# A change to a kernel

A Trainium2 kernel in Tile for eight cores. Each change is traced through the code before it is run; then its result is given, and at the end why.

## The inputs

From the reference program:

~~~python
D_MODEL = 1024
BATCH = 1
SEQ = 256
DEPTH = 2
CHUNK = 64
N_A_LAYERS = max(1, DEPTH // 2)
N_B_LAYERS = DEPTH - N_A_LAYERS
GLA_HEADS = 4
GLA_DK = D_MODEL // 2 // GLA_HEADS
GLA_DV = D_MODEL // GLA_HEADS
GLA_GATE_RANK = 16
GLA_GATE_TAU = 16.0
GLA_HK = GLA_HEADS * GLA_DK
GLA_HV = GLA_HEADS * GLA_DV
GLA_IN = 2 * GLA_HK + 2 * GLA_HV + GLA_GATE_RANK
DIFF_HEADS = 8
DIFF_DH = D_MODEL // (2 * DIFF_HEADS)
DIFF_DV = 2 * DIFF_DH
DIFF_QK = DIFF_HEADS * DIFF_DH
Q_BLOCK = 128
REL_BUCKETS = 32
REL_MAX_DIST = 128
MOE_GROUPS = 4
MOE_EXPERTS_PER_GROUP = 4
MOE_EXPERTS = MOE_GROUPS * MOE_EXPERTS_PER_GROUP
MOE_TOPK = 2
MOE_FF = D_MODEL // 2
DEEPNORM_ALPHA = (2.0 * DEPTH) ** 0.25
DEEPNORM_BETA = (8.0 * DEPTH) ** -0.25
LN_EPS = 1e-5
NEG_INF = -1e30
kernel_name = 'hybrid_gla_diffattn_hmoe_yoco'
_drawn_inputs = setup_float32
def setup_float32(seed: int = 0) -> dict:
    key = jax.random.key(0)
    ks = jax.random.split(key, 24)
    def nrm(k, shape, scale):
        return jax.random.normal(k, shape, jnp.float32) * scale
    D = D_MODEL
    return {
        'x': nrm(ks[0], (BATCH, SEQ, D), 1.0),
        'a_w_in': nrm(ks[1], (N_A_LAYERS, D, GLA_IN), D ** -0.5),
        'a_w_gate2': nrm(ks[2], (N_A_LAYERS, GLA_GATE_RANK, GLA_HK), GLA_GATE_RANK ** -0.5),
        'a_b_gate': nrm(ks[3], (N_A_LAYERS, GLA_HK), 0.1),
        'a_g_norm': 1.0 + nrm(ks[4], (N_A_LAYERS, GLA_HV), 0.02),
        'a_w_out': nrm(ks[5], (N_A_LAYERS, GLA_HV, D), GLA_HV ** -0.5 * DEEPNORM_BETA),
        'kv_w': nrm(ks[6], (D, 2 * DIFF_QK + DIFF_HEADS * DIFF_DV), D ** -0.5),
        'b_w_q': nrm(ks[7], (N_B_LAYERS, D, 2 * DIFF_QK), D ** -0.5),
        'b_lam_q1': nrm(ks[8], (N_B_LAYERS, DIFF_DH), 0.1),
        'b_lam_k1': nrm(ks[9], (N_B_LAYERS, DIFF_DH), 0.1),
        'b_lam_q2': nrm(ks[10], (N_B_LAYERS, DIFF_DH), 0.1),
        'b_lam_k2': nrm(ks[11], (N_B_LAYERS, DIFF_DH), 0.1),
        'b_g_sub': 1.0 + nrm(ks[12], (N_B_LAYERS, DIFF_DV), 0.02),
        'b_w_out': nrm(ks[13], (N_B_LAYERS, DIFF_HEADS * DIFF_DV, D), (DIFF_HEADS * DIFF_DV) ** -0.5 * DEEPNORM_BETA),
        'rel_table': nrm(ks[14], (REL_BUCKETS, DIFF_HEADS), 0.2),
        'moe_w_group': nrm(ks[15], (DEPTH, D, MOE_GROUPS), D ** -0.5),
        'moe_b_group': nrm(ks[16], (DEPTH, MOE_GROUPS), 0.01),
        'moe_w_router': nrm(ks[17], (DEPTH, D, MOE_EXPERTS), D ** -0.5),
        'moe_b_router': nrm(ks[18], (DEPTH, MOE_GROUPS, MOE_EXPERTS_PER_GROUP), 0.01),
        'moe_w_gate': nrm(ks[19], (DEPTH, MOE_EXPERTS, D, MOE_FF), D ** -0.5),
        'moe_w_up': nrm(ks[20], (DEPTH, MOE_EXPERTS, D, MOE_FF), D ** -0.5),
        'moe_w_down': nrm(ks[21], (DEPTH, MOE_EXPERTS, MOE_FF, D), MOE_FF ** -0.5 * DEEPNORM_BETA),
        'ln_g': 1.0 + nrm(ks[22], (DEPTH, 2, D), 0.02),
        'ln_b': nrm(ks[23], (DEPTH, 2, D), 0.02),
    }
def setup_float32(seed=0):
    import zlib
    import numpy as np
    out = dict(_drawn_inputs(seed))
    spreads = {}
    factors = {'a_b_gate': 4.601,
     'a_g_norm': 7.799,
     'b_lam_k1': 8.0,
     'b_lam_q2': 8.0,
     'b_g_sub': 8.0,
     'moe_b_group': 7.457,
     'moe_b_router': 7.872}
    for name, (base, spread) in spreads.items():
        noise = np.random.default_rng([zlib.crc32(name.encode()), seed]).standard_normal(out[name].shape)
        drawn = base * np.exp(spread * noise) if base else spread * noise
        out[name] = jnp.asarray(drawn.astype(out[name].dtype))
    for name, factor in factors.items():
        out[name] = (out[name] * factor).astype(out[name].dtype)
    return out
def setup_inputs():
    return {k: jnp.asarray(v).astype(jnp.bfloat16) for k, v in setup_float32(0).items()}
~~~

## The kernel

This version passes the check below. Parts that the changes do not touch are left out, as marked.

~~~python
import math
import numpy as np
import concourse.bass as bass
from concourse import mybir
BF = mybir.dt.bfloat16
F32 = mybir.dt.float32
I32 = mybir.dt.int32
ALU = mybir.AluOpType
ACT = mybir.ActivationFunctionType
AX = mybir.AxisListType
G = [list(range(8))]
R8 = ("core_a", "core_b", "hbm")
# ... lines 13 to 15 left out
LAMBDA_INIT = 0.8 - 0.6 * math.exp(-0.3)
# ... lines 17 to 29 left out
def rel_bucket_of(rel):
# ... lines 31 to 35 left out
    for i, edge in enumerate(BUCKET_EDGES):
        if n >= edge:
            large = 9 + i
    return base + min(large, 15)
BUCKET_EDGES = (12, 16, 23, 32, 46, 64, 91)
C_ID, C_TRI, C_PRE, C_IOTA, C_CH, C_PM, C_U, C_END = 0, 128, 256, 384, 672, 680, 808, 872
B_E, B_SJ, B_END = 0, 384, 512
def const_block():
    c = np.zeros((128, C_END), np.float32)
    p = np.arange(128)
    c[:, C_ID:C_ID + 128] = np.eye(128)
    c[:, C_TRI:C_TRI + 128] = (p[:, None] > p[None, :]) & (p[:, None] // 64 == p[None, :] // 64)
    c[:, C_PRE:C_PRE + 128] = p[:, None] <= p[None, :]
    slot = np.arange(288) + 1
    c[:, C_IOTA:C_IOTA + 288] = np.where(slot <= 256, slot, 512)[None, :]
    c[:, C_CH:C_CH + 2] = p[:, None] // 64 == np.arange(2)[None, :]
    c[p, C_PM + ((p // 16) % 4) * 32 + (p // 64) * 16 + p % 16] = 1.0
    for u in range(2):
        c[p, C_U + u * 32 + u * 16 + p % 16] = 1.0
    return c
def short_block():
    c = np.zeros((32, B_END), np.float32)
    for idx in range(383):
        c[rel_bucket_of(idx - 255), B_E + idx] = 1.0
    p = np.arange(128)
    c[(p // 16) % 4, B_SJ + p] = 1.0
    return c
def sel_block():
    p = np.arange(128)
    key = (p // 64) * 16 + p % 16
    return (key[:, None] == key[None, :]).astype(np.float32) / 1024.0
def kernel(tc, ins, outs):
    import ml_dtypes
    nc = tc.nc
    out = outs[0]
    pid_s = nc.sync.partition_id()
    pid_v = nc.vector.partition_id()
    pid_g = nc.gpsimd.partition_id()
    head = nc.sync.snap(pid_s // 2)
    cst_d = nc.inline_tensor(const_block().astype(ml_dtypes.bfloat16), name="cst_d")
    sht_d = nc.inline_tensor(short_block().astype(ml_dtypes.bfloat16), name="sht_d")
    sel_d = nc.inline_tensor(sel_block(), name="sel_d")
    sync_dep = mybir.DependencyInfo(mybir.DependencyClass.Sync, mybir.DependencyReason.DATA)
    from contextlib import ExitStack
# ... lines 80 to 86 stand in the diff
        def T(name, shape, dt=BF):
# ... lines 88 to 95 stand in the diff
            dma(out=x_sb[:, t, :], in_=ins["x"][0, t * 128:(t + 1) * 128, :])
        cst = T("cst", [128, C_END])
        nc.scalar.dma_start(out=cst[:], in_=cst_d[:, :])
        ident = cst[:, C_ID:C_ID + 128]
        w_in = ins["a_w_in"][0].rearrange("(k p) f -> p k f", p=128)
        wlr = T("wlr", [128, 8, 16])
        dma(out=wlr[:], in_=w_in[:, :, 3072:3088])
        wk = T("wk_w", [128, 8, 128])
        dma(out=wk[:], in_=w_in[:, :, bass.ds(head * 128 + 512, 128)])
        wv = T("wv_w", [128, 8, 256])
        dma(out=wv[:], in_=w_in[:, :, bass.ds(head * 256 + 1024, 256)])
        wr = T("wr_w", [128, 8, 128])
        dma(out=wr[:], in_=w_in[:, :, bass.ds(pid_s * 128 + 2048, 128)])
        wq = T("wq_w", [128, 8, 128])
        dma(out=wq[:], in_=w_in[:, :, bass.ds(head * 128, 128)])
        wo = [T(f"wo{l}", [128, 1024]) for l in range(2)]
        dma(out=wo[0][:], in_=ins["a_w_out"][0])
        gdma = nc.gpsimd.dma_start
# ... lines 114 to 133 stand in the diff
        for i, n in enumerate(("b_lam_q1", "b_lam_k1", "b_lam_q2", "b_lam_k2")):
# ... lines 135 to 143 stand in the diff
            dma(after, out=rw[:, l, :, 4:20], in_=ins["moe_w_router"][l].rearrange("(k c) e -> c k e", c=128))
        ewg = [[T(f"ewg{l}{e}", [128, 8, 512]) for e in range(2)] for l in range(2)]
        ewu = [[T(f"ewu{l}{e}", [128, 8, 512]) for e in range(2)] for l in range(2)]
        ewd = [[T(f"ewd{l}{e}", [128, 4, 1024]) for e in range(2)] for l in range(2)]
        def moe_pieces(l):
            out_ = []
            for e in range(2):
                for dst, n in ((ewg[l][e], "moe_w_gate"), (ewu[l][e], "moe_w_up")):
                    src = ins[n][l, e].rearrange("(k p) f -> p k f", p=128)
                    for h in range(2):
                        out_.append((dst[:, h * 4:(h + 1) * 4, :], src[:, h * 4:(h + 1) * 4, :]))
            for e in range(2):
                src = ins["moe_w_down"][l, e].rearrange("(k p) f -> p k f", p=128)
                for h in range(2):
                    out_.append((ewd[l][e][:, h * 2:(h + 1) * 2, :], src[:, h * 2:(h + 1) * 2, :]))
            return out_
        pieces = [moe_pieces(l) for l in range(2)]
        def load_pieces(l, n, after=None):
            for _ in range(n):
                dst, src = pieces[l].pop(0)
# ... lines 164 to 179 stand in the diff
        onesq2 = T("onesq2", [128, 128])
        nc.vector.memset(onesq2[:], 1.0 / 128.0)
        copy_rr = [0]
# ... lines 183 to 202 stand in the diff
            for k in range(8):
                nc.tensor.transpose(pt[:, k * 128:(k + 1) * 128], x_sb[:, t, k * 128:(k + 1) * 128], ident)
            for hf in range(2):
                evac(xT[:, hf * 4:hf * 4 + 4, t * 128:(t + 1) * 128],
                     pt[:, hf * 512:(hf + 1) * 512].rearrange("p (k t) -> p k t", k=4))
        lrT = T("lrT", [17, 256])
        nc.vector.memset(lrT[:], 1.0)
        p0 = bank()
        for k in range(8):
            mm(p0[0:16, 0:256], lhsT=wlr[:, k, :], rhs=xT[:, k, :], start=(k == 0), stop=(k == 7))
        nc.vector.tensor_copy(lrT[0:16, :], p0[0:16, 0:256])
# ... lines 214 to 250 stand in the diff
        rt = T("rt", [128, 256], F32)
# ... lines 252 to 257 stand in the diff
        Sb = T("Sb", [128, 4, 256])
        for c in range(4):
            t, lo = c // 2, (c % 2) * 64
            sp = bank()
            mm(sp[:, 0:256], lhsT=kd[lo:lo + 64, t * 128:(t + 1) * 128], rhs=vs[lo:lo + 64, t, :], start=True, stop=True)
            if c == 0:
                nc.vector.tensor_copy(S[:, c, :], sp[:, 0:256])
            else:
                nc.vector.scalar_tensor_tensor(S[:, c, :], S[:, c - 1, :], dec[:, c:c + 1], sp[:, 0:256], op0=ALU.mult, op1=ALU.add)
            nc.scalar.copy(Sb[:, c, :], S[:, c, :])
        op_ = bank()
        for c in range(4):
            for hf in range(2):
                mm(op_[:, hf * 256 + c * 64:hf * 256 + c * 64 + 64], lhsT=Sb[:, c, hf * 128:(hf + 1) * 128],
                   rhs=qT[:, c * 64:(c + 1) * 64], start=True, stop=True)
        osq = T("osq", [128, 512])
        nc.scalar.activation(osq[:], op_[:], ACT.Square)
        half = nc.vector.snap(pid_v % 2)
        og = T("og", [128, 256])
        nc.vector.scalar_tensor_tensor(og[:], op_[:, bass.ds(half * 256, 256)], gnh[:, 0:1], sr[:], op0=ALU.mult, op1=ALU.mult)
        rstd = T("rstd", [128, 2], F32)
        rsd = T("rsd", [128, 2], F32)
        def rms(nh, ones):
            b = bank()
            for t in range(2):
                for hf in range(nh):
                    mm(b[:, t:t + 1], lhsT=osq[:, hf * 256 + t * 128:hf * 256 + t * 128 + 128], rhs=ones[:, 0:1],
                       start=(hf == 0), stop=(hf == nh - 1))
            nc.scalar.activation(rsd[:], b[:, 0:2], ACT.Sqrt, bias=eps_t[:])
            nc.vector.reciprocal(rstd[:], rsd[:])
        rms(2, onesq)
        ybuf = T("ybuf", [128, 2, 1024])
        recv = T("recv", [128, 2, 1024])
        def outproj(og_t, w):
            for t in range(2):
                for hf in range(2):
                    b = bank()
# ... lines 295 to 313 stand in the diff
                    n += cc.remote_dma_broadcast_einops(
                        recv[:, t, :], ybuf[:, t, :], remote_sem=cc.sems[0],
                        rearrange="R (S i) f -> S (R i) f", sizes=dict(S=8, i=16))
                cc.wait_inc(cc.sems[0], n, acquire=[recv[:]])
            for u in range(2):
                for g in range(4):
                    c0 = (g % 2) * 512 + u * 256
                    mm(b[g * 32:(g + 1) * 32, 0:256], lhsT=cst[:, C_U + u * 32:C_U + u * 32 + 32],
                       rhs=recv[:, g // 2, c0:c0 + 256], start=False, stop=(u == 1), tile_position=(0, g * 32))
            return b
        hb = T("hb", [128, 256])
        h32 = T("h32", [128, 256], F32)
        zf = T("zf", [128, 256], F32)
        zu = T("zu", [128, 256], F32)
        zs = T("zs", [128, 256], F32)
        st2 = T("st2", [128, 2], F32)
        lnt = T("lnt", [128, 4], F32)
        def owner_ln(i, b):
            z = b[:, 0:256]
            nc.scalar.activation(zs[:], z, ACT.Square, accum_out=st2[:, 1:2])
# ... lines 334 to 347 stand in the diff
        def transpose_h():
# ... lines 349 to 358 stand in the diff
            for j in range(4):
                for hf in range(2):
                    k = j * 2 + hf
                    mm(b[0:32, 0:20], lhsT=hT[:, hf, j * 32:(j + 1) * 32],
                       rhs=rw[:, l, k, :], start=False, stop=(k == 7))
            gm = wk_.tile([32, 8], F32, name="gm")
            ngm, gs, rg, nm, es_, rs = (gm[:, k:k + 1] for k in range(6))
            nc.vector.tensor_reduce(ngm, b[0:32, 0:4], axis=AX.X, op=ALU.max, negate=True)
            ge = wk_.tile([32, 4], F32, name="ge")
            nc.scalar.activation(ge[:], b[0:32, 0:4], ACT.Exp, bias=ngm, accum_out=gs)
            pen = wk_.tile([32, 4], F32, name="pen")
            nc.vector.tensor_scalar(pen[:], b[0:32, 0:4], ngm, 1e30, op0=ALU.add, op1=ALU.mult)
            em = wk_.tile([32, 16], F32, name="em")
            nc.vector.tensor_tensor(em[:].rearrange("p (g e) -> p g e", g=4), b[0:32, 4:20].rearrange("p (g e) -> p g e", g=4),
                                    pen[:].unsqueeze(2).to_broadcast([32, 4, 4]), op=ALU.add)
            nc.vector.tensor_reduce(nm, em[:], axis=AX.X, op=ALU.max, negate=True)
            m8 = wk_.tile([32, 8], F32, name="m8")
            nc.vector.max(m8[:], em[:])
            nc.vector.reciprocal(rg, gs)
            ex = wk_.tile([32, 16], F32, name="ex")
            nc.scalar.activation(ex[:], em[:], ACT.Exp, bias=nm)
# ... lines 380 to 387 stand in the diff
                    n += cc.remote_dma_broadcast_einops(
                        hall[:, t, :], hb[t * 64:(t + 1) * 64, :], remote_sem=cc.sems[0],
# ... lines 390 to 395 stand in the diff
                    rearrange="R (t i) (S e) -> S (R i) t e", sizes=dict(S=8, t=2, i=16, e=2))
                cc.wait_inc(cc.sems[0], n, acquire=[hall[:]])
                cc.wait_inc(cc.sems[1], m, acquire=[w2[:]])
        iota = cst[:, C_IOTA:C_IOTA + 288]
        posm = T("posm", [128, 4], F32)
        w2h = T("w2h", [128, 4], F32)
        P_ = T("P_", [128, 2, 2 * 96])
        Pw = T("Pw", [128, 2, 2 * 96])
        PwT = T("PwT", [128, 2, 256])
        xe = xT
        hd = T("hd", [128, 2, 4, 96])
        tg = T("tg", [128, 2, 384], F32)
        tu = T("tu", [128, 2, 384], F32)
# ... lines 409 to 414 stand in the diff
            it = iota[:, r * C:(r + 1) * C]
            Pv = P_[:, :, 0:2 * C]
            Pwv = Pw[:, :, 0:2 * C]
            for t in range(2):
                nc.vector.tensor_tensor(Pv[:, t, :].rearrange("p (e s) -> p e s", e=2), it.unsqueeze(1).to_broadcast([128, 2, C]),
                                        posm[:, 2 * t:2 * t + 2].unsqueeze(2).to_broadcast([128, 2, C]), op=ALU.is_equal)
                nc.gpsimd.tensor_tensor(Pwv[:, t, :].rearrange("p (e s) -> p e s", e=2), Pv[:, t, :].rearrange("p (e s) -> p e s", e=2),
                                        w2h[:, 2 * t:2 * t + 2].unsqueeze(2).to_broadcast([128, 2, C]), op=ALU.mult)
            kb = 512 // (2 * C)
            for q in range(8 // kb):
                b = bank()
                for kk in range(kb):
                    k = q * kb + kk
                    for t in range(2):
                        mm(b[:, kk * 2 * C:(kk + 1) * 2 * C], lhsT=hall[:, t, k * 128:(k + 1) * 128],
                           rhs=Pv[:, t, :], start=(t == 0), stop=(t == 1))
                evac(xe[:, q * kb:(q + 1) * kb, 0:2 * C], b[:, 0:kb * 2 * C].rearrange("p (k s) -> p k s", k=kb))
            for e in range(2):
                gb = []
                for w in (ewg[l][e], ewu[l][e]):
                    b = bank()
                    for m in range(4):
                        for k in range(8):
                            mm(b[:, m * C:(m + 1) * C], lhsT=w[:, k, m * 128:(m + 1) * 128], rhs=xe[:, k, e * C:(e + 1) * C],
                               start=(k == 0), stop=(k == 7))
                    gb.append(b[:, 0:4 * C])
                tgv, tuv = tg[:, e, 0:4 * C], tu[:, e, 0:4 * C]
                nc.scalar.activation(tgv, gb[0], ACT.Tanh, scale=0.5)
                nc.vector.scalar_tensor_tensor(tuv, tgv, 1.0, gb[0], op0=ALU.add, op1=ALU.mult)
                nc.vector.tensor_tensor(hd[:, e, :, 0:C], tuv.rearrange("p (m s) -> p m s", m=4),
                                        gb[1].rearrange("p (m s) -> p m s", m=4), op=ALU.mult)
                if e == 0:
                    b = bank(BF, 1024)
                    if two:
                        for t in range(2):
                            nc.tensor.transpose(b[:, t * 128:(t + 1) * 128], Pwv[:, t, :], ident)
                        nc.scalar.copy(PwT[:, 0, :], b[:, 0:256])
                    else:
                        for ee in range(2):
                            for t in range(2):
                                nc.tensor.transpose(b[0:C, ee * 256 + t * 128:ee * 256 + (t + 1) * 128], Pwv[:, t, ee * C:(ee + 1) * C], ident)
                        nc.scalar.copy(PwT[0:C, :, :].rearrange("p e t -> p (e t)"), b[0:C, 0:512])
            if two:
                for hf in range(2):
                    b = bank()
                    for m in range(4):
                        for e in range(2):
                            mm(b[e * 64:(e + 1) * 64, :], lhsT=hd[:, e, m, 0:C], rhs=ewd[l][e][:, m, hf * 512:(hf + 1) * 512],
                               start=(m == 0), stop=(m == 3))
                    evac(ye[:, 0, hf * 512:(hf + 1) * 512], b[:])
            else:
                for e in range(2):
                    for hf in range(2):
                        b = bank()
                        for m in range(4):
                            mm(b[0:C, :], lhsT=hd[:, e, m, 0:C], rhs=ewd[l][e][:, m, hf * 512:(hf + 1) * 512],
                               start=(m == 0), stop=(m == 3))
                        evac(ye[0:C, e, hf * 512:(hf + 1) * 512], b[0:C, :])
            for t in range(2):
                for hf in range(2):
                    b = bank()
                    cols = slice(hf * 512, (hf + 1) * 512)
                    if two:
                        mm(b[:], lhsT=PwT[:, 0, t * 128:(t + 1) * 128], rhs=ye[:, 0, cols], start=True, stop=True)
                    else:
                        for e in range(2):
# ... lines 481 to 487 stand in the diff
            C = CAPS[l]
            w2f = w2[:].rearrange("p t e -> p (t e)")
            mask = wk_.tile([128, 4], BF, name="mask")
            nc.vector.tensor_scalar(mask[:], w2f, 0.0, None, op0=ALU.is_gt)
            nc.vector.tensor_scalar(w2h[:], w2f, 0.5, None, op0=ALU.mult)
# ... lines 493 to 506 stand in the diff
                with tc.If(n > r * C):
                    moe_round(l, r)
# ... lines 509 to 556 stand in the diff
            n = cc.remote_dma_broadcast_einops(hTa[:], hT[:].rearrange("p h t -> p (h t)"), remote_sem=cc.sems[0], repeat="R p f -> S p R f")
            cc.wait_inc(cc.sems[0], n, acquire=[hTa[:]])
        hv = hTa[:].rearrange("p r (h j t i) -> p h j t r i", h=2, t=2, j=4)
        def hblk(k):
            return hv[:, k % 2, k // 2]
        qkb = []
        for which in range(2):
            b = bank()
            for k in range(8):
                mm(b[:, 0:256], lhsT=wqk[:, k, 2 * which:2 * which + 2, :], rhs=hblk(k), start=(k == 0), stop=(k == 7))
            qkb.append(b)
# ... lines 568 to 575 stand in the diff
            mm(b[:, 0:256], lhsT=wav[:, k, :], rhs=hblk(k), start=(k == 0), stop=(k == 7))
        vT = T("vT", [128, 256])
        nc.scalar.copy(vT[:], b[:, 0:256])
        b = bank(BF, 1024)
        for t in range(2):
# ... lines 581 to 625 stand in the diff
            ns = [cc.remote_dma_broadcast_einops(
                hall[:, t, :], hb[t * 64:(t + 1) * 64, :], remote_sem=cc.sems[t],
                repeat="R (j i) f -> S (R i) (j f)", sizes=dict(j=4, i=16, f=256)) for t in range(2)]
            for t in range(2):
                cc.wait_inc(cc.sems[t], ns[t], acquire=[hall[:, t, :]])
        for t in range(2):
            nc.sync.dma_start(out=ov[t], in_=hall[:, t, :])
~~~

## The check

Each version is built for the chip and then run in the instruction-level simulator with its race detector on. The run must end, and the outputs must be finite and agree with the reference within bounds. A version can fail by a data race, a semaphore race, a deadlock, NaN or inf, wrong values, a read of memory that it has not written, or a refusal by the build. The simulator fills memory that was never written with NaN and refuses most reads of bytes that still belong to an earlier tile. Tile gives a tile its slot at its first write; tiles of one tag take their slots in the order in which the code first writes them, while other ready work may be reordered; a deadlock over slots is found when the kernel is built.

## Change 1, to the kernel above

~~~diff
--- before.py
+++ after.py
@@ -80,7 +80,8 @@
     with ExitStack() as es:
         sb = es.enter_context(tc.sbuf_pool(name="sb", bufs=1))
         wk_ = es.enter_context(tc.sbuf_pool(name="wk", bufs=2))
-        ps = es.enter_context(tc.psum_pool(name="ps", bufs=8))
+        ps = es.enter_context(tc.psum_pool(name="ps", bufs=7))
+        pz = es.enter_context(tc.psum_pool(name="pz", bufs=1))
         dr = es.enter_context(tc.tile_pool(name="dr", bufs=1, space=bass.MemoryType.DRAM))
         def bank(dt=F32, cols=512):
             return ps.tile([128, cols], dt, name="bank", tag="bank")
@@ -88,8 +89,8 @@
             return sb.tile(shape, dt, name=name)
         def dma(after=None, **kw):
             d = nc.sync.dma_start(**kw)
-            if after is not None:
-                tc.add_manual_dep(d.ins, after.ins.name, sync_dep)
+            for g in after or ():
+                tc.add_manual_dep(d.ins, g.ins.name, sync_dep)
             return d
         x_sb = T("x_sb", [128, 2, 1024])
         for t in range(2):
@@ -114,20 +115,23 @@
         wg2 = T("wg2", [17, 128])
         gdma(out=wg2[0:16, :], in_=ins["a_w_gate2"][0])
         gdma(out=wg2[16:17, :], in_=ins["a_b_gate"][:, :])
+        lnp = T("lnp", [4, 2, 4, 256])
+        for i, n in enumerate(("ln_g", "ln_b")):
+            gdma(out=lnp[:, i, :, :], in_=ins[n][:, :, :].rearrange("l s (j f) -> j (l s) f", j=4))
+        sht = T("sht", [32, B_END])
+        gdma(out=sht[:], in_=sht_d[:, :])
         gn = T("gn", [128, 1])
         gdma(out=gn[:], in_=ins["a_g_norm"][:, :].rearrange("o p -> p o"))
+        sel = T("sel", [128, 128], F32)
+        gdma(out=sel[:], in_=sel_d[:, :])
         xo = T("xo", [128, 256])
         for t in range(2):
             for j in range(4):
                 gdma(out=xo[t * 64 + j * 16:t * 64 + j * 16 + 16, :],
                      in_=ins["x"][0, bass.ds(pid_g * 16 + t * 128, 16), j * 256:(j + 1) * 256])
-        sht = T("sht", [32, B_END])
-        gdma(out=sht[:], in_=sht_d[:, :])
-        sel = T("sel", [128, 128], F32)
-        gdma(out=sel[:], in_=sel_d[:, :])
-        lnp = T("lnp", [4, 2, 4, 256])
-        for i, n in enumerate(("ln_g", "ln_b")):
-            gdma(out=lnp[:, i, :, :], in_=ins[n][:, :, :].rearrange("l s (j f) -> j (l s) f", j=4))
+        rb = T("rb", [1, 2, 20])
+        gdma(out=rb[:, :, 0:4], in_=ins["moe_b_group"][:, :].unsqueeze(0))
+        gdma(out=rb[:, :, 4:20], in_=ins["moe_b_router"][:, :, :].rearrange("l g e -> l (g e)").unsqueeze(0))
         tcol = T("tcol", [32, 1])
         gdma(out=tcol[:], in_=ins["rel_table"][:, :])
         lamv = T("lamv", [128, 4, 64])
@@ -135,9 +139,6 @@
             gdma(out=lamv[:, i, :], in_=ins[n][:, :].to_broadcast([128, 64]))
         gsub = T("gsub", [128, 1])
         gdma(out=gsub[:], in_=ins["b_g_sub"][:, :].rearrange("o p -> p o"))
-        rb = T("rb", [1, 2, 20])
-        gdma(out=rb[:, :, 0:4], in_=ins["moe_b_group"][:, :].unsqueeze(0))
-        gdma(out=rb[:, :, 4:20], in_=ins["moe_b_router"][:, :, :].rearrange("l g e -> l (g e)").unsqueeze(0))
         rw = T("rw", [128, 2, 8, 20])
         def load_rw(l, after=None):
             dma(after, out=rw[:, l, :, 0:4], in_=ins["moe_w_group"][l].rearrange("(k c) e -> c k e", c=128))
@@ -164,16 +165,17 @@
                 dma(after, out=dst, in_=src)
         wqk = T("wqk", [128, 8, 4, 64])
         wav = T("wav", [128, 8, 128])
-        def load_attn(after=None):
-            kvw = ins["kv_w"][:, :].rearrange("(k p) f -> p k f", p=128)
-            qw = ins["b_w_q"][0].rearrange("(k p) f -> p k f", p=128)
+        kvw = ins["kv_w"][:, :].rearrange("(k p) f -> p k f", p=128)
+        qw = ins["b_w_q"][0].rearrange("(k p) f -> p k f", p=128)
+        def load_attn_qk(after=None):
             for i, (src, base) in enumerate(((qw, 0), (qw, 512), (kvw, 0), (kvw, 512))):
                 dma(after, out=wqk[:, :, i, :], in_=src[:, :, bass.ds(pid_s * 64 + base, 64)])
+        def load_attn_v(after=None):
             dma(after, out=wav[:], in_=kvw[:, :, bass.ds(pid_s * 128 + 1024, 128)])
             dma(after, out=wo[1][:], in_=ins["b_w_out"][0])
         load_rw(0)
-        load_pieces(0, 4)
-        ones_bf = T("ones_bf", [128, 128])
+        load_pieces(0, 3)
+        ones_bf = T("ones_bf", [128, 512])
         nc.vector.memset(ones_bf[:], 1.0)
         onesq = T("onesq", [128, 128])
         nc.vector.memset(onesq[:], 1.0 / 256.0)
@@ -183,20 +185,26 @@
         def evac(dst, src):
             copy_rr[0] ^= 1
             if copy_rr[0]:
-                nc.vector.tensor_copy(dst, src)
-            else:
-                nc.scalar.copy(dst, src)
+                return nc.vector.tensor_copy(dst, src)
+            return nc.scalar.copy(dst, src)
         mm = nc.tensor.matmul
         eps_t = T("eps_t", [128, 1], F32)
         nc.vector.memset(eps_t[:], EPS)
         scr = T("scr", [128, 1], F32)
         pinned = tc.keep_in_program_order
-        def table(f):
-            pinned(nc.scalar.activation(scr[:], eps_t[:], f))
+        order_dep = mybir.DependencyInfo(mybir.DependencyClass.NoSync, mybir.DependencyReason.DATA)
+        def table(f, behind=None):
+            a = nc.scalar.activation(scr[:], eps_t[:], f)
+            if behind is None:
+                pinned(a)
+            else:
+                tc.add_manual_dep(a.ins, behind.ins.name, order_dep)
         def warm(n):
             b = bank()
             for _ in range(n):
-                pinned(mm(b[:], lhsT=ident, rhs=cst[:, 0:512], start=True, stop=True))
+                pinned(mm(b[:], lhsT=ones_bf[:, 0:128], rhs=ones_bf[:], start=True, stop=True))
+        table(ACT.Softplus)
+        warm(7)
         xT = T("xT", [128, 8, 256])
         for t in range(2):
             pt = bank(BF, 1024)
@@ -214,37 +222,35 @@
         zp = bank()
         for t in range(2):
             mm(zp[:, t * 128:(t + 1) * 128], lhsT=lrT[:, t * 128:(t + 1) * 128], rhs=wg2[:], start=True, stop=True)
-        za = T("za", [128, 256], F32)
-        nc.scalar.activation(za[:], zp[:, 0:256], ACT.Abs)
-        nc.scalar.activation(za[:], za[:], ACT.Exp, scale=-1.0)
-        zl = T("zl", [128, 256], F32)
-        nc.scalar.activation(zl[:], za[:], ACT.Ln, bias=1.0)
         la = T("la", [128, 256])
-        nc.vector.scalar_tensor_tensor(la[:], zp[:, 0:256], 0.0, zl[:], op0=ALU.min, op1=ALU.subtract)
+        sp_ = nc.scalar.activation(la[:], zp[:, 0:256], ACT.Softplus, scale=-1.0)
+        table(ACT.Exp, sp_)
+        kd = T("kd", [128, 256])
+        kp = bank()
+        for t in range(2):
+            for k in range(8):
+                mm(kp[:, t * 128:(t + 1) * 128], lhsT=xT[:, k, t * 128:(t + 1) * 128], rhs=wk[:, k, :], start=(k == 0), stop=(k == 7))
+        vs = T("vs", [128, 2, 256])
+        vp = bank()
+        for t in range(2):
+            for k in range(8):
+                mm(vp[:, t * 256:(t + 1) * 256], lhsT=xT[:, k, t * 128:(t + 1) * 128], rhs=wv[:, k, :], start=(k == 0), stop=(k == 7))
+        nc.scalar.copy(vs[:].rearrange("p t v -> p (t v)"), vp[:])
         cp = bank()
         for t in range(2):
             mm(cp[:, t * 128:(t + 1) * 128], lhsT=cst[:, C_TRI:C_TRI + 128], rhs=la[:, t * 128:(t + 1) * 128], start=True, stop=True)
             mm(cp[:, 256 + 2 * t:258 + 2 * t], lhsT=la[:, t * 128:(t + 1) * 128], rhs=cst[:, C_CH:C_CH + 2], start=True, stop=True)
         ek = T("ek", [128, 260], F32)
-        nc.scalar.activation(ek[:], cp[:, 0:260], ACT.Exp, scale=1.0 / 16.0)
+        nc.scalar.activation(ek[:], cp[:, 0:260], ACT.Exp, scale=-1.0 / 16.0)
         dec = ek[:, 256:260]
-        kd = T("kd", [128, 256])
-        kp = bank()
-        for t in range(2):
-            for k in range(8):
-                mm(kp[:, t * 128:(t + 1) * 128], lhsT=xT[:, k, t * 128:(t + 1) * 128], rhs=wk[:, k, :], start=(k == 0), stop=(k == 7))
         nc.vector.tensor_tensor(kd[:], kp[:, 0:256], ek[:, 0:256], op=ALU.mult)
-        vs = T("vs", [128, 2, 256])
-        vp = bank()
-        for t in range(2):
-            for k in range(8):
-                mm(vp[:, t * 256:(t + 1) * 256], lhsT=xT[:, k, t * 128:(t + 1) * 128], rhs=wv[:, k, :], start=(k == 0), stop=(k == 7))
-        nc.scalar.copy(vs[:].rearrange("p t v -> p (t v)"), vp[:])
-        qT = T("qT", [128, 256])
-        qp = bank()
-        for k in range(8):
-            mm(qp[:, 0:256], lhsT=wq[:, k, :], rhs=xT[:, k, :], start=(k == 0), stop=(k == 7))
-        nc.scalar.mul(qT[:], qp[:, 0:256], 128.0 ** -0.5)
+        lng = T("lng", [128, 4, 256])
+        lnb = T("lnb", [128, 4, 256])
+        for i, dst in enumerate((lng, lnb)):
+            for hf in range(2):
+                b = bank()
+                pinned(mm(b[:], lhsT=sht[0:4, B_SJ:B_SJ + 128], rhs=lnp[:, i, hf * 2:hf * 2 + 2, :], start=True, stop=True))
+                pinned(evac(dst[:, hf * 2:hf * 2 + 2, :].rearrange("p a f -> p (a f)"), b[:]))
         rp = bank()
         for k in range(8):
             mm(rp[:, 0:256], lhsT=wr[:, k, :], rhs=xT[:, k, :], start=(k == 0), stop=(k == 7))
@@ -252,6 +258,11 @@
         nc.scalar.activation(rt[:], rp[:, 0:256], ACT.Tanh, scale=0.5)
         sr = T("sr", [128, 256], F32)
         nc.vector.scalar_tensor_tensor(sr[:], rt[:], 1.0, rp[:, 0:256], op0=ALU.add, op1=ALU.mult)
+        qT = T("qT", [128, 256])
+        qp = bank()
+        for k in range(8):
+            mm(qp[:, 0:256], lhsT=wq[:, k, :], rhs=xT[:, k, :], start=(k == 0), stop=(k == 7))
+        nc.scalar.mul(qT[:], qp[:, 0:256], 128.0 ** -0.5)
         gnh = T("gnh", [128, 1], F32)
         nc.scalar.mul(gnh[:], gn[:], 0.5)
         S = T("S", [128, 4, 256], F32)
@@ -295,19 +306,19 @@
                     mm(b[:], lhsT=og_t[:, t * 128:(t + 1) * 128], rhs=w[:, hf * 512:(hf + 1) * 512], start=True, stop=True)
                     dst = ybuf[:, t, hf * 512:(hf + 1) * 512]
                     if hf == 0:
-                        nc.vector.tensor_scalar(dst, b[:], rstd[:, t:t + 1], None, op0=ALU.mult)
+                        v_ = nc.vector.tensor_scalar(dst, b[:], rstd[:, t:t + 1], None, op0=ALU.mult)
                     else:
-                        last = nc.scalar.activation(dst, b[:], ACT.Copy, scale=rstd[:, t:t + 1])
-            return last
+                        a_ = nc.scalar.activation(dst, b[:], ACT.Copy, scale=rstd[:, t:t + 1])
+            return v_, a_
         alphaI = T("alphaI", [128, 128], F32)
         nc.vector.tensor_scalar(alphaI[:], ident, ALPHA, None, op0=ALU.mult)
         xo32 = T("xo32", [128, 256], F32)
         nc.gpsimd.tensor_copy(xo32[:], xo[:])
-        def to_owner(res, nwarm=6):
-            b = bank()
+        def residual(res):
+            b = pz.tile([128, 512], F32, name="zb")
             mm(b[:, 0:256], lhsT=alphaI[:], rhs=res, start=True, stop=False)
-            table(ACT.Sqrt)
-            warm(nwarm)
+            return b
+        def to_owner(b):
             with tc.collective(replica_groups=G, shared_outs=[recv[:]], sems=1) as cc:
                 n = 0
                 for t in range(2):
@@ -334,14 +345,16 @@
             nc.vector.tensor_scalar(zf[:], z, 1.0, 0.0, op0=ALU.mult, op1=ALU.add, accum_out=st2[:, 0:1])
             s = bank()
             mm(s[:, 0:2], lhsT=sel[:], rhs=st2[:], start=True, stop=True)
-            mean, var, sd, rs = (lnt[:, k:k + 1] for k in range(4))
+            var, sd, rs = (lnt[:, k:k + 1] for k in range(3))
+            mean = lnt[:, 3:4]
             nc.vector.tensor_copy(mean, s[:, 0:1])
             nc.vector.scalar_tensor_tensor(var, mean, mean, s[:, 1:2], op0=ALU.mult, op1=ALU.subtract, reverse1=True)
-            nc.scalar.activation(sd, var, ACT.Sqrt, bias=eps_t[:])
-            table(ACT.Exp)
+            sq = nc.scalar.activation(sd, var, ACT.Sqrt, bias=eps_t[:])
+            if i < 3:
+                table(ACT.Exp, sq)
             nc.vector.scalar_tensor_tensor(zu[:], zf[:], mean, lng[:, i, :], op0=ALU.subtract, op1=ALU.mult)
             nc.vector.reciprocal(rs, sd)
-            nc.vector.scalar_tensor_tensor(hb[:], zu[:], rs, lnb[:, i, :], op0=ALU.mult, op1=ALU.add)
+            gates["hb"] = nc.vector.scalar_tensor_tensor(hb[:], zu[:], rs, lnb[:, i, :], op0=ALU.mult, op1=ALU.add)
             if i < 3:
                 nc.vector.scalar_tensor_tensor(h32[:], zu[:], rs, lnb[:, i, :], op0=ALU.mult, op1=ALU.add)
         hT = T("hT", [128, 2, 128])
@@ -349,10 +362,12 @@
             b = bank(BF, 1024)
             for hf in range(2):
                 nc.tensor.transpose(b[:, hf * 128:(hf + 1) * 128], hb[:, hf * 128:(hf + 1) * 128], cst[:, C_PM:C_PM + 128])
-            nc.vector.tensor_copy(hT[:].rearrange("p h t -> p (h t)"), b[:, 0:256])
+            gates["hT"] = nc.vector.tensor_copy(hT[:].rearrange("p h t -> p (h t)"), b[:, 0:256])
         hall = T("hall", [128, 2, 1024])
         w2 = T("w2", [128, 2, 2], F32)
         cmb = T("cmb", [32, 16], F32)
+        router_out = [None]
+        gates = {}
         def router(l):
             b = bank()
             mm(b[0:32, 0:20], lhsT=ones_bf[0:1, 0:32], rhs=rb[:, l, :], start=True, stop=False)
@@ -380,8 +395,8 @@
             ex2 = wk_.tile([32, 16], F32, name="ex2")
             nc.vector.scalar_tensor_tensor(ex2[:], em[:], m8[:, 1:2], ex[:], op0=ALU.is_ge, op1=ALU.mult, accum_out=es_)
             nc.vector.reciprocal(rs, es_)
-            nc.vector.tensor_scalar(cmb[:], ex2[:], rs, rg, op0=ALU.mult, op1=ALU.mult)
-        def gather_h(l):
+            router_out[0] = nc.vector.tensor_scalar(cmb[:], ex2[:], rs, rg, op0=ALU.mult, op1=ALU.mult)
+        def gather_h(l, on_cmb=None):
             with tc.collective(replica_groups=G, shared_outs=[hall[:], w2[:]], sems=2) as cc:
                 n = 0
                 for t in range(2):
@@ -390,6 +405,7 @@
                         repeat="R (j i) f -> S (R i) (j f)", sizes=dict(j=4, i=16, f=256))
                 transpose_h()
                 router(l)
+                gates["cmb"] = router_out[0]
                 warm(8)
                 m = cc.remote_dma_broadcast_einops(
                     w2[:], cmb[:], remote_sem=cc.sems[1],
@@ -409,6 +425,7 @@
         ye = T("ye", [128, 2, 1024])
         cnt_f = T("cnt_f", [128, 4], F32)
         cnt_i = T("cnt_i", [1, 1], I32)
+        tail = {}
         def moe_round(l, r):
             C = CAPS[l]
             two = C <= 64
@@ -481,7 +498,7 @@
                             mm(b[:], lhsT=PwT[0:C, e, t * 128:(t + 1) * 128], rhs=ye[0:C, e, cols], start=(e == 0), stop=(e == 1))
                     dst = ybuf[:, t, cols]
                     if r == 0:
-                        evac(dst, b[:])
+                        tail[hf] = evac(dst, b[:])
                     else:
                         nc.vector.tensor_tensor(dst, dst, b[:], op=ALU.add)
         def moe(l, loads):
@@ -493,14 +510,16 @@
             b = bank()
             mm(b[:, 0:2], lhsT=cst[:, C_PRE:C_PRE + 128], rhs=mask[:, 0:2], start=True, stop=True)
             mm(b[:, 2:4], lhsT=cst[:, C_PRE:C_PRE + 128], rhs=mask[:, 2:4], start=True, stop=False)
-            mm(b[:, 2:4], lhsT=ones_bf[:], rhs=mask[:, 0:2], start=False, stop=True)
-            mm(b[:, 4:6], lhsT=ones_bf[:], rhs=mask[:, 0:2], start=True, stop=False)
-            mm(b[:, 4:6], lhsT=ones_bf[:], rhs=mask[:, 2:4], start=False, stop=True)
+            mm(b[:, 2:4], lhsT=ones_bf[:, 0:128], rhs=mask[:, 0:2], start=False, stop=True)
+            mm(b[:, 4:6], lhsT=ones_bf[:, 0:128], rhs=mask[:, 0:2], start=True, stop=False)
+            mm(b[:, 4:6], lhsT=ones_bf[:, 0:128], rhs=mask[:, 2:4], start=False, stop=True)
             pos = nc.vector.tensor_tensor(posm[:], b[:, 0:4], mask[:], op=ALU.mult)
-            loads(pos)
             nc.vector.tensor_reduce(cnt_f[0:1, 0:1], b[0:1, 4:6], axis=AX.X, op=ALU.max)
             nc.vector.tensor_copy(cnt_i[:], cnt_f[0:1, 0:1])
             moe_round(l, 0)
+            z = residual(h32[:])
+            table(ACT.Sqrt, tail[1])
+            loads(tuple(tail.values()))
             n = nc.values_load(cnt_i[0:1, 0:1], engines=(mybir.EngineType.PE, mybir.EngineType.DVE, mybir.EngineType.Activation, mybir.EngineType.Pool),
                                min_val=0, max_val=256)
             def more(r):
@@ -509,48 +528,58 @@
                     if (r + 1) * C < 256:
                         more(r + 1)
             more(1)
-        g0 = outproj(og, wo[0])
-        load_pieces(0, 3, g0)
-        lng = T("lng", [128, 4, 256])
-        lnb = T("lnb", [128, 4, 256])
-        for i, dst in enumerate((lng, lnb)):
-            for hf in range(2):
-                b = bank()
-                mm(b[:], lhsT=sht[0:4, B_SJ:B_SJ + 128], rhs=lnp[:, i, hf * 2:hf * 2 + 2, :], start=True, stop=True)
-                evac(dst[:, hf * 2:hf * 2 + 2, :].rearrange("p a f -> p (a f)"), b[:])
+            return z
+        z = residual(xo32[:])
+        gs_ = outproj(og, wo[0])
+        load_pieces(0, 3, gs_)
+        Bt = T("Bt", [128, 256])
+        nc.gpsimd.memset(Bt[0:64, 192:256], -1e30)
         tb = T("tb", [32, 128])
-        nc.vector.tensor_copy(tb[:], tcol[:, 0:1].to_broadcast([32, 128]))
+        pinned(nc.vector.tensor_copy(tb[:], tcol[:, 0:1].to_broadcast([32, 128])))
         b = bank()
-        mm(b[:, 0:384], lhsT=tb[:], rhs=sht[0:32, B_E:B_E + 384], start=True, stop=True)
+        pinned(mm(b[:, 0:384], lhsT=tb[:], rhs=sht[0:32, B_E:B_E + 384], start=True, stop=True))
         trow = T("trow", [128, 384])
-        nc.scalar.copy(trow[:], b[:, 0:384])
+        pinned(nc.vector.tensor_copy(trow[:], b[:, 0:384]))
         td = dr.tile([128 * 384], BF, name="td")
         gdma(out=td[:].rearrange("(p f) -> p f", p=128), in_=trow[:])
-        Bt = T("Bt", [128, 256])
-        gdma(out=Bt[:], in_=td[127:127 + 128 * 383].rearrange("(p f) -> p f", p=128)[:, 0:256])
-        nc.vector.memset(Bt[0:64, 192:256], -1e30)
+        skew = td[127:127 + 128 * 383].rearrange("(p f) -> p f", p=128)
+        gdma(out=Bt[0:64, 0:192], in_=skew[0:64, 0:192])
+        gdma(out=Bt[64:128, :], in_=skew[64:128, 0:256])
         lt = T("lt", [128, 4], F32)
-        lj = T("lj", [128, 64], F32)
-        for i in range(2):
-            nc.vector.tensor_tensor(lj[:], lamv[:, 2 * i, :], lamv[:, 2 * i + 1, :], op=ALU.mult)
-            nc.vector.tensor_reduce(lt[:, i:i + 1], lj[:], axis=AX.X, op=ALU.add)
-        nc.scalar.activation(lt[:, 0:2], lt[:, 0:2], ACT.Exp)
+        lj = T("lj", [128, 2, 64], F32)
+        lv = lamv[:].rearrange("p (i two) d -> p i two d", two=2)
+        pinned(nc.vector.tensor_tensor(lj[:], lv[:, :, 0, :], lv[:, :, 1, :], op=ALU.mult))
+        pinned(nc.vector.tensor_reduce(lt[:, 0:2], lj[:], axis=AX.X, op=ALU.add))
+        gs2 = T("gs2", [128, 1], F32)
+        pinned(nc.vector.tensor_scalar(gs2[:], gsub[:], 1.0 - LAMBDA_INIT, None, op0=ALU.mult))
         lam = lt[:, 2:3]
-        nc.vector.tensor_tensor(lt[:, 3:4], lt[:, 0:1], lt[:, 1:2], op=ALU.subtract)
-        nc.vector.tensor_scalar(lam, lt[:, 3:4], LAMBDA_INIT, -1.0, op0=ALU.add, op1=ALU.mult)
-        gs2 = T("gs2", [128, 1], F32)
-        nc.scalar.mul(gs2[:], gsub[:], 1.0 - LAMBDA_INIT)
-        z = to_owner(xo32[:])
+        def finish_lambda():
+            nc.scalar.activation(lt[:, 0:2], lt[:, 0:2], ACT.Exp)
+            nc.vector.tensor_tensor(lt[:, 3:4], lt[:, 0:1], lt[:, 1:2], op=ALU.subtract)
+            nc.vector.tensor_scalar(lam, lt[:, 3:4], LAMBDA_INIT, -1.0, op0=ALU.add, op1=ALU.mult)
+        to_owner(z)
         owner_ln(0, z)
+        load_pieces(0, 2, (gates["hb"],))
         gather_h(0)
-        def loads0(ins_):
-            load_pieces(0, 5, ins_)
-            load_attn(ins_)
-            load_rw(1, ins_)
-        moe(0, loads0)
-        z = to_owner(h32[:])
+        finish_lambda()
+        load_pieces(0, 4, (gates["cmb"],))
+        load_attn_qk()
+        def loads0(g):
+            load_attn_v(g)
+            load_rw(1)
+            load_pieces(1, 2)
+        z = moe(0, loads0)
+        to_owner(z)
         owner_ln(1, z)
         transpose_h()
+        load_pieces(1, 10, (gates["hT"],))
+        sb_ = []
+        for t in range(2):
+            K = 128 * (t + 1)
+            for sc in range(2):
+                b = bank()
+                pinned(mm(b[:, 0:K], lhsT=ident, rhs=Bt[:, 256 - K:256], start=True, stop=False))
+                sb_.append(b)
         warm(6)
         hTa = T("hTa", [128, 8, 256])
         with tc.collective(replica_groups=G, shared_outs=[hTa[:]], sems=1) as cc:
@@ -568,8 +597,7 @@
         qa = T("qa", [128, 256])
         ka = T("ka", [128, 256])
         nc.scalar.mul(qa[:], qkb[0][:, 0:256], 0.125)
-        kai = nc.vector.tensor_copy(ka[:], qkb[1][:, 0:256])
-        load_pieces(1, 12, kai)
+        nc.vector.tensor_copy(ka[:], qkb[1][:, 0:256])
         va = T("va", [128, 2, 128])
         b = bank()
         for k in range(8):
@@ -581,45 +609,42 @@
             nc.tensor.transpose(b[:, t * 128:(t + 1) * 128], vT[:, t * 128:(t + 1) * 128], ident)
         nc.vector.tensor_copy(va[:].rearrange("p t v -> p (t v)"), b[:, 0:256])
         wT = T("wT", [128, 3, 128])
-        for t in range(2):
+        ob = bank()
+        for t in (1, 0):
             K = 128 * (t + 1)
-            off = 256 - K
-            pr = []
-            for s in range(2):
-                b = bank()
-                mm(b[:, 0:K], lhsT=qa[s * 64:(s + 1) * 64, t * 128:(t + 1) * 128], rhs=ka[s * 64:(s + 1) * 64, 0:K], start=True, stop=True)
-                sc = wk_.tile([128, 256], F32, name=f"sc{s}")
-                nc.vector.tensor_tensor(sc[:, 0:K], b[:, 0:K], Bt[:, off:256], op=ALU.add)
-                mx = wk_.tile([128, 4], F32, name=f"mx{s}")
-                nc.vector.tensor_reduce(mx[:, 0:1], sc[:, 0:K], axis=AX.X, op=ALU.max)
-                nc.vector.tensor_scalar(mx[:, 1:2], mx[:, 0:1], -1.0, None, op0=ALU.mult)
-                p = wk_.tile([128, 256], F32, name=f"pr{s}")
-                nc.scalar.activation(p[:, 0:K], sc[:, 0:K], ACT.Exp, bias=mx[:, 1:2], accum_out=mx[:, 2:3])
-                nc.vector.reciprocal(mx[:, 3:4], mx[:, 2:3])
-                pr.append((p, mx))
-            (p1, x1), (p2, x2) = pr
-            c2 = wk_.tile([128, 1], F32, name="c2")
-            nc.vector.tensor_tensor(c2[:], x2[:, 3:4], lam, op=ALU.mult)
-            nc.vector.tensor_scalar(p1[:, 0:K], p1[:, 0:K], x1[:, 3:4], None, op0=ALU.mult)
-            wb = wk_.tile([128, 256], BF, name="wb")
-            nc.vector.scalar_tensor_tensor(wb[:, 0:K], p2[:, 0:K], c2[:], p1[:, 0:K], op0=ALU.mult, op1=ALU.add)
-            b = bank(BF, 1024)
+            bs = sb_[2 * t:2 * t + 2]
+            for sc in range(2):
+                mm(bs[sc][:, 0:K], lhsT=qa[sc * 64:(sc + 1) * 64, t * 128:(t + 1) * 128],
+                   rhs=ka[sc * 64:(sc + 1) * 64, 0:K], start=False, stop=True)
+            st = wk_.tile([128, 6], F32, name="st")
+            pb = wk_.tile([128, 512], BF, name="pb")
+            for sc in range(2):
+                nc.vector.tensor_reduce(st[:, sc:sc + 1], bs[sc][:, 0:K], axis=AX.X, op=ALU.max, negate=True)
+                last_exp = nc.scalar.activation(pb[:, sc * K:(sc + 1) * K], bs[sc][:, 0:K], ACT.Exp,
+                                                bias=st[:, sc:sc + 1], accum_out=st[:, 2 + sc:3 + sc])
+            nc.vector.reciprocal(st[:, 4:6], st[:, 2:4])
+            dg = wk_.tile([128, 2, 128], BF, name="dg")
+            nc.vector.tensor_scalar(dg[:, 0, :], ident, st[:, 4:5], None, op0=ALU.mult)
+            nc.vector.tensor_scalar(dg[:, 1, :], ident, st[:, 5:6], lam, op0=ALU.mult, op1=ALU.mult)
+            b = bank()
             for kk in range(t + 1):
-                nc.tensor.transpose(b[:, kk * 128:(kk + 1) * 128], wb[:, kk * 128:(kk + 1) * 128], ident)
-            evac(wT[:, t:t + t + 1, :].rearrange("p a b -> p (a b)"), b[:, 0:K])
-        ob = bank()
-        mm(ob[:, 0:128], lhsT=va[:, 0, :], rhs=wT[:, 0, :], start=True, stop=True)
-        for kk in range(2):
-            mm(ob[:, 128:256], lhsT=va[:, kk, :], rhs=wT[:, 1 + kk, :], start=(kk == 0), stop=(kk == 1))
+                for sc in range(2):
+                    mm(b[:, kk * 128:(kk + 1) * 128], lhsT=pb[:, sc * K + kk * 128:sc * K + (kk + 1) * 128], rhs=dg[:, sc, :],
+                       start=(sc == 0), stop=(sc == 1))
+            nc.vector.tensor_copy(wT[:, t:t + t + 1, :].rearrange("p a b -> p (a b)"), b[:, 0:K])
+            for kk in range(t + 1):
+                mm(ob[:, t * 128:(t + 1) * 128], lhsT=va[:, kk, :], rhs=wT[:, t + kk, :], start=(kk == 0), stop=(kk == t))
+        table(ACT.Sqrt, last_exp)
         nc.scalar.activation(osq[:, 0:256], ob[:, 0:256], ACT.Square)
         rms(1, onesq2)
         nc.vector.tensor_scalar(og[:], ob[:, 0:256], gs2[:, 0:1], None, op0=ALU.mult)
-        g1 = outproj(og, wo[1])
-        z = to_owner(h32[:])
+        z = residual(h32[:])
+        gs_ = outproj(og, wo[1])
+        to_owner(z)
         owner_ln(2, z)
         gather_h(1)
-        moe(1, lambda ins_: None)
-        z = to_owner(h32[:])
+        z = moe(1, lambda g: None)
+        to_owner(z)
         owner_ln(3, z)
         ov = out[0].rearrange("(t p) d -> t p d", p=128)
         with tc.collective(replica_groups=G, shared_outs=[hall[:]], sems=2) as cc:
~~~

### Trace

**Step 1. Hunks in order.**
- Pools: `ps` drops from 8 to 7 slots; `pz` adds one PSUM slot.
- `dma`: `after` becomes an iterable of gates.
- gpsimd loads: `lnp`, `sht`, `sel`, `rb` move; no new shape.
- Attention loads are split into `load_attn_qk` and `load_attn_v`; the first load takes 3 pieces; `ones_bf` grows to 512 columns.
- `evac` returns its instruction; `table` gains `behind`; `warm` reads `ones_bf`; one `Softplus` table and `warm(7)` are added early.
- Gate: `Softplus` replaces Abs/Exp/Ln; `kp`, `vp` come before `cp`; `lng`/`lnb` and `qT` move.
- `outproj` returns two gates; `residual` uses `pz`, and `to_owner` takes its bank.
- `owner_ln`: columns of `lnt` are permuted; `gates` entries are stored.
- `router`, `gather_h`, `moe_round`, `moe`: gates, `tail`, early residual.
- Main body: `Bt` halves, `lj`, `finish_lambda`, load placement, four score banks `sb_`.
- Attention: bias preloaded in PSUM, `pb`/`dg` matmuls in place of transposes, `t` order (1, 0).

**Step 2. Pieces and gates.** Does any weight piece stay unloaded? `moe_pieces` makes 2·2·2 + 2·2 = 12. Layer 0 pops 3, 3, 2, 4 = 12. Layer 1 pops 2 in `loads0` and 10 after `transpose_h`, again 12. Every `after` passed is None or a tuple: `gs_`, `(gates["hb"],)`, `(gates["cmb"],)`, `tuple(tail.values())`, `(gates["hT"],)`. `gates = {}` stands below the definition of `owner_ln` but above its first call, so the closure is filled. `wqk`, `wav`, `wo[1]` and `rw` layer 1 are all loaded by program order before their readers.

Can a gate wait on its own consequence? The last layer 0 pieces wait on `cmb`, which needs no expert weight. `load_attn_v` waits on the round 0 evacuations, which need layer 0 pieces placed before it. The layer 1 pieces behind it are used only after attention. No cycle appears.

**Step 3. Softplus sign.** Previously `la = min(z,0) - ln(1+exp(-|z|))`, the log-sigmoid. Now `ACT.Softplus, scale=-1.0` gives ln(1+exp(-z)), its negative. `ek` changes its scale to `-1.0 / 16.0`, and both the 256 `cp` columns and the four `dec` columns come through that one activation. The sign cancels everywhere `la` is seen. Operands are PSUM in, bf16 SBUF out, legal for ScalarE. The Trainium skill's page on ScalarE lists functions with an ellipsis and does not name Softplus, so its availability is left as a residual risk. `eps_t` is memset before `table(ACT.Softplus)`, and `ones_bf` before `warm(7)`.

**Step 4. PSUM slots at the front.** First writes run warm, pt, pt, p0, zp, kp, vp, then cp. With 7 slots `cp` takes a slot freed by warm, pt or p0. `kp` remains until `ek`, which needs only `cp`. The four `lng`/`lnb` banks wait on gpsimd loads of `lnp` and `sht`, which wait on nothing here. `evac` returns an instruction on both paths, so `pinned` has an operand.

**Step 5. The residual bank.** Can the accumulation be lost between `residual` and `to_owner`? `mm(b[:, 0:256], lhsT=alphaI[:], rhs=res, start=True, stop=False)` sets bits on four quadrants and 256 columns. The Trainium skill's PSUM page says a `first_mm` clears the whole bank, so another group there would destroy the sum. `pz` is its own one-slot pool with only this tile, so no other bank shares it. The later `start=False` matmuls of `to_owner` add, each into 32 partitions.

Is the slot free each time? The reader is `owner_ln` (`zs`, `zf`). The next residual reads `h32`, written in that same `owner_ln` after `zf`; no tile needs two slots at once. In layer 0 `z` is written before the `tc.If` rounds, which touch only `ps` banks and `ybuf`. `h32` is rewritten only in the next `owner_ln`, after the residual read it. The calls use `z` itself, and `moe` returns it.

**Step 6. Engine of `tail[1]`.** `table(ACT.Sqrt, tail[1])` is an order-only edge. Is its source on ScalarE? Printed evac counts are 4 for xT, 4 for `lng`/`lnb`, 2 or 4 for `xe`, 2 or 4 for `ye`, 4 for the tail. Each is even, so `hf == 0` lands on VectorE and `hf == 1` on ScalarE. The same holds in layer 1, since `wT` now uses a plain copy.

**Step 7. `owner_ln` and lambda.** `var, sd, rs` are columns 0 to 2 and `mean` is column 3; no two overlap. `lv` splits 4 as `(i two)`, so `lv[:, :, 0, :]` is q1, q2 and `lv[:, :, 1, :]` is k1, k2; the reduction gives both dots. `finish_lambda` writes `lam` before attention reads it, with the sign negative as before.

**Step 8. Bt.** Are all bytes written? The memset covers rows 0–63, columns 192–255; the DMAs cover rows 0–63, columns 0–191, and rows 64–127, all columns. That is the whole tile, without overlap. `skew` ends at 127 + 49024 = 49151, inside 49152. `tcol` loads before `tb`, and `td` is written before it is read through a tracked tile.

**Step 9. Score banks.** For t=0 K=128, bias `Bt[:, 128:256]`; for t=1 K=256, `Bt[:, 0:256]`; the old offset agrees. `sb_[2*t:2*t+2]` picks the right pair. Identity times -1e30 stays finite, and zeros times it stay zero.

Do the K=64 row tiles collide with the earlier full-array write? `qa` depends on `qkb` matmuls issued after the pinned identity matmuls, and the Trainium skill's TensorE page says matmuls complete in program order. The two K=64 matmuls of one `t` go to different banks.

Do the slots suffice? Four `sb_`, one warm, two `qkb` make 7. The `wav` bank takes the warm slot, whose only accesses are its matmuls. The transpose bank takes a `qkb` slot once `qa` or `ka` is read. In the loop, `b` and `ob` are needed beside four `sb_`: 6. If slots went strictly round, `wav` would wait on `sb_[0]`, but allocation is from the free pool, so that closes.

**Step 10. Softmax by matmul.** `pb` offsets reach 512 at K=256. `lhsT=pb` block and `rhs=dg` give, at key row and query column, p·r; sc=0 and sc=1 accumulate, so the result is p1/s1 + lam·p2/s2, already transposed. Group kk=0 is finished before kk=1's start clears the bank. `wT` slices are 1:3 for t=1 and 0:1 for t=0; `ob` uses `t + kk`, matching them. In `ob`, t=1's group precedes t=0's start in program order. The two pointer scalars `st[:, 5:6]` and `lam` are both fp32. Rounding `pb` and the reciprocals to bf16 costs about as much as the old bf16 `wb`. Accumulators `st` are fp32.

**Step 11. Weighing.** SBUF shrinks: `za`, `zl`, `sc`, `pr` go. No certain fault stands. The riskiest new access is the bias held in four banks over the collective, closed by separate banks, `start=False` on the scores, and the count of 7. Remaining doubts are Softplus support and a gate taken from inside the collective. A pass is forecast.

Verdict before the run: it passes the check (chance of passing: 80 in 100).

### Result

The version passed the check.

## Why change 1 passed

A near version deadlocked:

~~~text
concourse.bass_interp.DeadlockException: Deadlock detected!
Tile bank_753 (needed by I-748, BassTileConditionalBlock from kernel.py::525) is waiting for a slot of tag 'bank' (without tag= or offset=, a tile's tag is its name) of pool 'ps' (bufs=8); only 1 of that tag's slots is held (by bank_726), but this control-flow block can't start until as many are free as its body uses.
If the tiles on a line above must be live at the same time, raise bufs= for their tag or give some of them another tag.
~~~

From that version to this one (the hunks that bear on the fault; 3 others are left out):

~~~diff
--- before.py
+++ after.py
@@ -81,5 +81,6 @@
         sb = es.enter_context(tc.sbuf_pool(name="sb", bufs=1))
         wk_ = es.enter_context(tc.sbuf_pool(name="wk", bufs=2))
-        ps = es.enter_context(tc.psum_pool(name="ps", bufs=8))
+        ps = es.enter_context(tc.psum_pool(name="ps", bufs=7))
+        pz = es.enter_context(tc.psum_pool(name="pz", bufs=1))
         dr = es.enter_context(tc.tile_pool(name="dr", bufs=1, space=bass.MemoryType.DRAM))
         def bank(dt=F32, cols=512):
@@ -315,5 +316,5 @@
         nc.gpsimd.tensor_copy(xo32[:], xo[:])
         def residual(res):
-            b = bank()
+            b = pz.tile([128, 512], F32, name="zb")
             mm(b[:, 0:256], lhsT=alphaI[:], rhs=res, start=True, stop=False)
             return b
~~~

The riskiest place is the residual sum, written after `moe_round(l, 0)` and kept across `tc.If(n > r * C)` until `to_owner`.

The near version took it with `b = bank()` from `ps`, `bufs=8`. Its message states the deciding rule: a control-flow block "can't start until as many are free as its body uses". One slot was held, by bank_726, and the block needing bank_753 still could not start, so its body counted all 8. The message does not name bank_726's line, but in the printed code the residual's bank is the only `ps` bank written before the block and read after it. It is freed only after `owner_ln`, which depends through `to_owner`, `recv` and `ybuf` on what the block writes, so neither moves. The build found this, so no program reached a chip.

Here `b = pz.tile([128, 512], F32, name="zb")` puts the sum in its own pool. No printed `ps` bank then needs to outlive the block's start, so all 7 can be free; the build accepted it. The four `sb_` banks are written after the first `moe` and used up before the second.

Before the change, `to_owner` opened its bank after `moe` had returned, so nothing was held over the block.

The one-bank score layout in hunks 4 and 5 is a separate fault, not run: the second `start=True` clears the first bias's bits (PSUM page), so the first score would overwrite that bias.

The trace in hindsight. Step 5 decided it, but only in part. It closed the `pz` tile through `has_written` bits and a single live tile. It never asked how many `ps` slots the `tc.If` block needs at its start, which is what the near version broke on.

Step 5 is false in "which touch only `ps` banks and `ybuf`": `moe_round` also writes `P_`, `Pw`, `PwT`, `xe`, `tg`, `tu`, `hd` and `ye`. None of these is the residual.

Step 6's "2 or 4" rests on the unprinted `CAPS`: 64 gives 2 and 96 gives 4.

The pass settles, for build and simulator, the Softplus doubt and the gate taken inside the collective.

To carry over. When a PSUM tile is moved to live across a `tc.If` whose body does not use it, compare the slots left of its tag with those of that tag the block's body uses, since a block whose body first writes all its tiles of that tag itself, as here, starts only when that many are free at once.
